# Rescheduling of the last block's top-k rounds, the bias construction, the V low-part split and the q_last copy on the vector engine around the prompt attention groups

A Trainium2 kernel in raw Bass, reviewed for correctness before it was run.

## The reference

~~~python
import jax, jax.numpy as jnp
from jax import lax
import numpy as np
D_MODEL = 2048
BATCH = 1
SEQ = 512
DEPTH = 1
DEC_BATCH = 8
DEC_SEQ = 8
PAST_LEN = 512
PAGE_SIZE = 128
N_HEADS = 8
HEAD_DIM = 128
D_ATT = N_HEADS * HEAD_DIM
N_KV_HEADS = 2
GROUP = N_HEADS // N_KV_HEADS
IDX_HEADS = 16
IDX_DIM = 64
TOPK_MAX = 256
D_CONV = 1024
CONV_WIDTH = 31
N_META = 16
Q_BLOCK = 128
N_BRANCH = 2
DEEPNORM_ALPHA = (2.0 * DEPTH) ** 0.25
DEEPNORM_BETA = (8.0 * DEPTH) ** -0.25
LN_EPS = 1e-5
NEG = -1e30
IN_SPLITS = (D_ATT, N_KV_HEADS * HEAD_DIM, N_KV_HEADS * HEAD_DIM, IDX_HEADS * IDX_DIM, IDX_DIM,
             IDX_HEADS, D_ATT, 2 * D_CONV, D_CONV, N_BRANCH * D_MODEL)
D_IN = sum(IN_SPLITS)
kernel_name = 'dsa_conformer_gated_hybrid_step'
def layer_norm(x, g, b):
    xf = x.astype(jnp.float32)
    mu = jnp.mean(xf, -1, keepdims=True)
    var = jnp.mean(jnp.square(xf - mu), -1, keepdims=True)
    return ((xf - mu) * lax.rsqrt(var + LN_EPS) * g.astype(jnp.float32) + b.astype(jnp.float32)).astype(x.dtype)
def alibi_slopes():
    return 2.0 ** (-8.0 * jnp.arange(1, N_HEADS + 1, dtype=jnp.float32) / N_HEADS)
def in_project(x, w_in, ln_idx_g, ln_idx_b):
    lead = x.shape[:-1]
    cuts = np.cumsum(IN_SPLITS)[:-1].tolist()
    q, k, v, iq, ik, iw, za, cu, zc, gt = jnp.split(x @ w_in, cuts, axis=-1)
    q = q.reshape(*lead, N_HEADS, HEAD_DIM)
    k = k.reshape(*lead, N_KV_HEADS, HEAD_DIM)
    v = v.reshape(*lead, N_KV_HEADS, HEAD_DIM)
    iq = iq.reshape(*lead, IDX_HEADS, IDX_DIM)
    ik = layer_norm(ik, ln_idx_g, ln_idx_b)
    ga, gb = jnp.split(cu, 2, axis=-1)
    u = ga * jax.nn.sigmoid(gb)
    gt = gt.reshape(*lead, N_BRANCH, D_MODEL)
    return q, k, v, iq, ik, iw, za, u, zc, gt
def indexer_scores(iq, iw, ik):
    s = jnp.einsum('bqhd,bkd->bqhk', iq, ik, preferred_element_type=jnp.float32) * (IDX_DIM ** -0.5)
    w = iw.astype(jnp.float32) * (IDX_HEADS ** -0.5)
    return jnp.einsum('bqhk,bqh->bqk', jax.nn.relu(s), w)
def sparse_attend(q, k_sel, v_sel, dist, valid):
    b, nq = q.shape[0], q.shape[1]
    qg = q.reshape(b, nq, N_KV_HEADS, GROUP, HEAD_DIM)
    logits = jnp.einsum('bqgrd,bqkgd->bqgrk', qg, k_sel, preferred_element_type=jnp.float32) * (HEAD_DIM ** -0.5)
    slopes = alibi_slopes().reshape(N_KV_HEADS, GROUP)
    logits = logits - slopes[None, None, :, :, None] * dist.astype(jnp.float32)[:, :, None, None, :]
    logits = jnp.where(valid[:, :, None, None, :], logits, NEG)
    p = jax.nn.softmax(logits, axis=-1)
    o = jnp.einsum('bqgrk,bqkgd->bqgrd', p.astype(v_sel.dtype), v_sel)
    return o.reshape(b, nq, D_ATT)
def depthwise_conv(u_ext, w_dw, b_dw):
    y = lax.conv_general_dilated(u_ext, w_dw[:, None, :].astype(u_ext.dtype), window_strides=(1,),
                                 padding='VALID', dimension_numbers=('NWC', 'WIO', 'NWC'),
                                 feature_group_count=D_CONV)
    return y + b_dw
def merge_and_norm(x, attn, za, c, zc, gt, ln_conv_g, ln_conv_b, w_att_out, w_conv_out, w_o, ln_post_g, ln_post_b):
    a_br = (attn * jax.nn.silu(za)) @ w_att_out
    c_br = (jax.nn.silu(layer_norm(c, ln_conv_g, ln_conv_b)) * jax.nn.silu(zc)) @ w_conv_out
    gate = jax.nn.sigmoid(gt.astype(jnp.float32)).astype(x.dtype)
    mixed = gate[..., 0, :] * a_br + gate[..., 1, :] * c_br
    return layer_norm(DEEPNORM_ALPHA * x + mixed @ w_o, ln_post_g, ln_post_b)
def setup_inputs(seed: int = 0) -> dict:
    key = jax.random.key(seed)
    ks = jax.random.split(key, 24)
    n_pages = PAST_LEN // PAGE_SIZE
    n_used = DEC_BATCH * n_pages
    n_phys = (n_used * 5 + 3) // 4
    f32 = jnp.float32
    nrm = lambda k, s: jax.random.normal(k, s, f32)
    page_table = jax.random.permutation(ks[6], n_phys)[:n_used].reshape(DEC_BATCH, n_pages).astype(jnp.int32)
    return {
        'x_prompt': nrm(ks[0], (BATCH, SEQ, D_MODEL)),
        'x_sample': nrm(ks[1], (DEC_BATCH, DEC_SEQ, D_MODEL)),
        'cache_k': nrm(ks[2], (n_phys, PAGE_SIZE, N_KV_HEADS, HEAD_DIM)),
        'cache_v': nrm(ks[3], (n_phys, PAGE_SIZE, N_KV_HEADS, HEAD_DIM)),
        'cache_idx_k': nrm(ks[4], (n_phys, PAGE_SIZE, IDX_DIM)),
        'state_conv': 0.5 * nrm(ks[5], (DEC_BATCH, CONV_WIDTH - 1, D_CONV)),
        'page_table': page_table,
        'meta_tokens': nrm(ks[7], (N_META, D_MODEL)),
        'w_in': nrm(ks[8], (D_MODEL, D_IN)) * D_MODEL ** -0.5,
        'ln_idx_g': 1.0 + 0.05 * nrm(ks[9], (IDX_DIM,)),
        'ln_idx_b': 0.02 * nrm(ks[10], (IDX_DIM,)),
        'w_dw': nrm(ks[11], (CONV_WIDTH, D_CONV)) * CONV_WIDTH ** -0.5,
        'b_dw': 0.02 * nrm(ks[12], (D_CONV,)),
        'ln_conv_g': 1.0 + 0.05 * nrm(ks[13], (D_CONV,)),
        'ln_conv_b': 0.02 * nrm(ks[14], (D_CONV,)),
        'w_att_out': nrm(ks[15], (D_ATT, D_MODEL)) * (D_ATT ** -0.5 * DEEPNORM_BETA),
        'w_conv_out': nrm(ks[16], (D_CONV, D_MODEL)) * (D_CONV ** -0.5 * DEEPNORM_BETA),
        'w_o': nrm(ks[17], (D_MODEL, D_MODEL)) * (D_MODEL ** -0.5 * DEEPNORM_BETA),
        'ln_post_g': 1.0 + 0.05 * nrm(ks[18], (D_MODEL,)),
        'ln_post_b': 0.02 * nrm(ks[19], (D_MODEL,)),
    }
def reference(x_prompt, x_sample, cache_k, cache_v, cache_idx_k, state_conv, page_table, meta_tokens,
              w_in, ln_idx_g, ln_idx_b, w_dw, b_dw, ln_conv_g, ln_conv_b, w_att_out, w_conv_out, w_o,
              ln_post_g, ln_post_b):
    B = x_prompt.shape[0]
    Lp = SEQ + N_META
    Lpad = -(-Lp // Q_BLOCK) * Q_BLOCK
    meta = jnp.broadcast_to(meta_tokens[None].astype(x_prompt.dtype), (B, N_META, D_MODEL))
    h = jnp.concatenate([meta, x_prompt, jnp.zeros((B, Lpad - Lp, D_MODEL), x_prompt.dtype)], axis=1)
    k_top_p = min(TOPK_MAX, SEQ // 4)
    pos = jnp.arange(Lpad)
    bidx = jnp.arange(B)[:, None, None]
    for _ in range(DEPTH):
        q, k, v, iq, ik, iw, za, u, zc, gt = in_project(h, w_in, ln_idx_g, ln_idx_b)
        def q_block(start):
            qb = lax.dynamic_slice_in_dim(q, start, Q_BLOCK, 1)
            iqb = lax.dynamic_slice_in_dim(iq, start, Q_BLOCK, 1)
            iwb = lax.dynamic_slice_in_dim(iw, start, Q_BLOCK, 1)
            qpos = start + jnp.arange(Q_BLOCK)
            sc = indexer_scores(iqb, iwb, ik)
            sc = jnp.where((pos[None, :] <= qpos[:, None])[None], sc, -jnp.inf)
            _, sel = lax.top_k(sc, k_top_p)
            valid = sel <= qpos[None, :, None]
            return sparse_attend(qb, k[bidx, sel], v[bidx, sel], qpos[None, :, None] - sel, valid)
        o_blocks = lax.map(q_block, jnp.arange(Lpad // Q_BLOCK) * Q_BLOCK)
        attn = jnp.transpose(o_blocks, (1, 0, 2, 3)).reshape(B, Lpad, D_ATT)
        u_ext = jnp.concatenate([jnp.zeros((B, CONV_WIDTH - 1, D_CONV), u.dtype), u], axis=1)
        c = depthwise_conv(u_ext, w_dw, b_dw)
        h_new = merge_and_norm(h, attn, za, c, zc, gt, ln_conv_g, ln_conv_b, w_att_out, w_conv_out, w_o,
                               ln_post_g, ln_post_b)
        k_prompt = k[:, :Lp]
        v_prompt = v[:, :Lp]
        idx_k_prompt = ik[:, :Lp]
        conv_prompt = u_ext[:, Lp:Lp + CONV_WIDTH - 1]
        h = h_new
    y_prompt = h[:, N_META:Lp]
    DB = x_sample.shape[0]
    L = PAST_LEN + DEC_SEQ
    k_top_s = min(TOPK_MAX, L // 4)
    qpos_s = PAST_LEN + jnp.arange(DEC_SEQ)
    bidx_s = jnp.arange(DB)[:, None, None]
    hs = x_sample
    for _ in range(DEPTH):
        q, k, v, iq, ik, iw, za, u, zc, gt = in_project(hs, w_in, ln_idx_g, ln_idx_b)
        ik_past = cache_idx_k[page_table].reshape(DB, PAST_LEN, IDX_DIM).astype(ik.dtype)
        ik_all = jnp.concatenate([ik_past, ik], axis=1)
        sc = indexer_scores(iq, iw, ik_all)
        sc = jnp.where((jnp.arange(L)[None, :] <= qpos_s[:, None])[None], sc, -jnp.inf)
        _, sel = lax.top_k(sc, k_top_s)
        valid = sel <= qpos_s[None, :, None]
        in_past = (sel < PAST_LEN)[..., None, None]
        sel_past = jnp.minimum(sel, PAST_LEN - 1)
        phys = page_table[bidx_s, sel_past // PAGE_SIZE]
        off = sel_past % PAGE_SIZE
        sel_new = jnp.clip(sel - PAST_LEN, 0, DEC_SEQ - 1)
        k_sel = jnp.where(in_past, cache_k[phys, off].astype(k.dtype), k[bidx_s, sel_new])
        v_sel = jnp.where(in_past, cache_v[phys, off].astype(v.dtype), v[bidx_s, sel_new])
        attn = sparse_attend(q, k_sel, v_sel, qpos_s[None, :, None] - sel, valid)
        u_ext = jnp.concatenate([state_conv.astype(u.dtype), u], axis=1)
        c = depthwise_conv(u_ext, w_dw, b_dw)
        hs_new = merge_and_norm(hs, attn, za, c, zc, gt, ln_conv_g, ln_conv_b, w_att_out, w_conv_out, w_o,
                                ln_post_g, ln_post_b)
        k_sample = k
        v_sample = v
        idx_k_sample = ik
        conv_sample = u_ext[:, DEC_SEQ:]
        hs = hs_new
    y_sample = hs
    return (y_prompt, y_sample, k_prompt, v_prompt, idx_k_prompt, conv_prompt,
            k_sample, v_sample, idx_k_sample, conv_sample)
_drawn_inputs = setup_inputs
def setup_inputs(seed=0):
    import zlib
    import numpy as np
    out = dict(_drawn_inputs(seed))
    spreads = {}
    factors = {'b_dw': 8.0, 'ln_conv_g': 8.0, 'ln_conv_b': 47.727, 'ln_post_b': 2.917, 'cache_k': 2.939}
    for name, (base, spread) in spreads.items():
        noise = np.random.default_rng([zlib.crc32(name.encode()), seed]).standard_normal(out[name].shape)
        drawn = base * np.exp(spread * noise) if base else spread * noise
        out[name] = __import__('jax').numpy.asarray(drawn.astype(out[name].dtype))
    for name, factor in factors.items():
        out[name] = (out[name] * factor).astype(out[name].dtype)
    return out
~~~

## The kernel before

This version passed the check below.

Parts that the change does not touch are left out, as marked.

~~~python
from contextlib import ExitStack
import concourse.bass as bass
import numpy as np
from concourse import mybir
F32 = mybir.dt.float32
F32R = mybir.dt.float32r
F16 = mybir.dt.float16
BF16 = mybir.dt.bfloat16
I32 = mybir.dt.int32
ALU = mybir.AluOpType
ACT = mybir.ActivationFunctionType
AX_X = mybir.AxisListType.X
ds = bass.ds
P = 128
D = 2048
SEQ = 512
META = 16
LP = SEQ + META
DB = 8
DS = 8
PAST = 512
PAGES = PAST // P
HEADS, DH, KVH = 8, 128, 2
GROUP = HEADS // KVH
IH, IDIM = 16, 64
DC = 1024
CW = 31
TAIL = CW - 1
ALPHA = 2.0 ** 0.25
EPS = 1e-5
TOK = LP + DB * DS
HALF = TOK // 2
OUTT = slice(META, TOK)
OUTW = TOK - META
OUTH = OUTW // 2
YROWS = [P, P, P, P, OUTW - 4 * P]
IQ0 = P
IQW = TOK - IQ0
KC = D // P
TILES = 5
ROWS = [P, P, P, P, TOK - 4 * P]
LAST = LP - 4 * P
SHALF = P // 2
SROWS = SHALF + LAST + DB // 2 * DS
LS = PAST + DS
CUT = dict(q=0, kv=1024, iq=1536, ik=2560, za=2640, ga=3664, gb=4688, zc=5712, gt=6736)
MASKED = -3.0e38
TAKEN = -3.4e38
BETWEEN = -3.2e38
FAR = -1.0e32
PAD = 8
TOP_P = min(256, SEQ // 4)
TOP_S = min(256, LS // 4)
EXT = TAIL + LP
UW = EXT + DB * (TAIL + DS)
N_KV, N_IK, N_IQ, N_Q, N_GT, N_ZA, N_CU, N_Z2, N_G2, N_BR, N_WO = 0, 4, 5, 13, 21, 45, 47, 71, 77, 85, 101
EXP_MASK = 127 << 23
EXP_ONE = 2.0 ** 23
SPLIT = 1024
MARGIN = 2
SCALE_UP = 2.0 ** (77 - MARGIN)
SCALE_DOWN = 2.0 ** (50 + MARGIN)
LATE_ROUNDS = 3
CHUNKS = 8
CU_STEP = 3
N_TAIL = N_G2 - 4
ZA_FIRST = N_CU - N_ZA
N_END = 117
C_OF = N_IQ
GT1 = N_ZA - N_GT
C_ID, C_TRI, C_DIV, C_SLOPE, C_PAD, C_NEW, C_DIV2, C_END = 0, 128, 256, 264, 267, 275, 291, 307
E_DIST, E_DIST4, E_END = 0, LP, 2 * LP
def shape_constants():
    c = np.zeros((P, C_END), np.float32)
    p = np.arange(P)
    c[:, C_ID:C_ID + P] = np.eye(P)
    c[:, C_TRI:C_TRI + P] = np.where(p[None, :] > p[:, None], MASKED, 0.0)
    c[:, C_DIV:C_DIV + DS] = (p[:, None] % DS) == np.arange(DS)[None, :]
    c[:, C_DIV2:C_DIV2 + LAST] = (p[:, None] % LAST) == np.arange(LAST)[None, :]
    for g in range(KVH):
        c[:, C_SLOPE + g] = 2.0 ** -(1.0 + g * GROUP + (p // DS) % GROUP)
    c[:, C_SLOPE + KVH] = 2.0 ** -(1.0 + p // LAST)
    c[:, C_PAD:C_PAD + PAD] = -MASKED
    c[LAST:, C_PAD + PAD - (TOP_S - TOP_P):C_PAD + PAD] = MASKED
    new = np.zeros((P, META), np.float32)
    for r in range(SROWS):
        seen = r + 1 if r < LAST else r % DS + 1
        new[r, seen:] = MASKED
    c[:, C_NEW:C_NEW + META] = new
    e = np.zeros((P, E_END), np.float32)
    k = np.arange(LP)
    e[:, E_DIST:E_DIST + LP] = k[None, :] - p[:, None]
    for r in range(SROWS):
        at = 4 * P + r if r < LAST else PAST + r % DS
        e[r, E_DIST4:E_DIST4 + LP] = k - at
    return c, e
# ... lines 97 to 111 left out
LANDED = landed_after()
def build(nc, x_prompt, x_sample, cache_k, cache_v, cache_idx_k, state_conv, page_table,
# ... lines 114 to 117 left out
    gates = nc.dram_tensor("gates_dram", [32, P, OUTW], F32)
    iw_dram = nc.dram_tensor("iw_dram", [ROWS[4], IH], F32)
    bias_dram = nc.dram_tensor("bias_dram", [SROWS, LP], F32)
# ... lines 121 to 123 left out
    XB = KC * TOK * 4
# ... lines 125 to 128 left out
    b_squares = at("b_squares", [P, 4, OUTW], BF16, XB + 8 * 4 * OUTW)
    y = at("y", [P, TILES, D], F32, 0)
    post_g = at("post_g", [P, D], F32, TILES * D * 4)
    post_b = at("post_b", [P, D], F32, (TILES + 1) * D * 4)
    w_extra = at("w_extra", [P, 2, D], F32R, (TILES + 2) * D * 4)
    W0 = 2 * XB
    BL = KC * P * 4
# ... lines 136 to 143 left out
    HB = 8 * TOK * 4
    xn = at("xn", [P, KC, TOK], F32, B0)
    qT = at("qT", [P, 8, TOK], F32, B0)
    iqT = at("iqT", [P, 8, TOK], F32, B0 + HB)
    zc = at("zc", [P, 8, TOK], F32, B0 + HB)
    vpage = at("vpage", [P, 4, PAGES, 2 * DH], F32, B0 + HB)
    dist_c = at("dist_c", [P, 2 * LP], F32, B0 + HB)
    idx_kT = at("idx_kT", [P, DB // 2, PAST], F32, B0 + HB + 4224)
# ... lines 152 to 160 left out
    w_last = at("w_last", [P, 2, SHALF], F32, R0 + 5760)
    kv = at("kv", [P, TILES, 2 * KVH * DH], F32, R0 + 7104)
    v_new = at("v_new", [DS, DB // 2, KVH * DH], F32, R0 + 7104)
    scores_s = at("scores_s", [P, KVH, LP], F32, R0 + 13120)
    S0 = R0 + 17344
# ... lines 166 to 169 left out
    scores = at("scores", [P, 2, LP], F32, S0 + 7264)
    ikiw = at("ikiw", [P, TILES, IDIM + IH], F32, S0 + 11488)
    tmp_gate = at("tmp_gate", [P, 2, OUTW], F32, S0 + 7264)
    pT = at("pT", [P, GROUP, 4 * P], F32, S0 + 12000)
    bias_s = at("bias_s", [P, LP], F32, S0 + 2048)
    p_hi = at("p_hi", [P, GROUP, 4 * P], F32R, S0 + 12000)
    p_lo = at("p_lo", [P, GROUP, 4 * P], F32R, B0 + HB)
    v_hi = at("v_hi", [P, 4, KVH * DH], F32R, B0 + HB + 8192)
    v_lo = at("v_lo", [P, 4, KVH * DH], F32R, B0 + HB + 12288)
    ikiwT = at("ikiwT", [IDIM + IH, TOK], F32, S0 + 17184)
    ikT2 = at("ikT2", [P, LP], F32, S0 + 15136)
    w_sel = at("w_sel", [P, DB, SHALF], F32, S0 + 17248)
    o_rows = at("o_rows", [P, KVH * DH], F32, R0 + 13120)
    q_last = at("q_last", [P, HEADS * LAST], F32, R0 + 4736)
    iq_new = at("iq_new", [P, DB // 2, 2, IH // 2 * DS], F32, S0 + 13088)
    q_new = at("q_new", [P, KVH, DB, GROUP * DS], F32, S0)
    pT_new = at("pT_new", [DS, 2, P], F32, R0 + 5248)
    U = at("U", [P, 8, UW], F32, R0)
# ... lines 188 to 201 left out
    pages = at("pages", [1, DB * PAGES], I32, M0 + 3360)
    ik_norm = at("ik_norm", [P, TILES, 2, IDIM], F32, M0 + 3488)
    few = at("few", [P, 2, LAST + DB // 2 * DS], F32, M0 + 3488 + 4096)
    probs = at("probs", [P, GROUP, 4 * P], F32, M0 + 3488)
# ... lines 206 to 211 left out
    tailT = at("tailT", [P, 8, TAIL + DB * DS], F32, M0 + 3488 + 4736)
    yst = at("yst", [P, TILES, 24], F32, M0 + 3488 + 4736)
    m_tmp = at("m_tmp", [P, 2, OUTW], F32, M0 + 3488)
    ident = cst[:, C_ID:C_ID + P]
# ... lines 216 to 222 left out
    wcol = small[:, 48:56]
    top8 = small[:, 56:64]
    neg_max = small[:, 88:96]
    exp_sum = small[:, 96:104]
# ... lines 227 to 243 left out
    with ExitStack() as ctx:
        ps_t = ctx.enter_context(nc.psum_tensor("ps", [P, 8 * 512], F32))
        ps = ps_t[:, :].rearrange("p (b n) -> p b n", b=8)
        def sem(name):
            return ctx.enter_context(nc.semaphore(name))
# ... lines 249 to 383 left out
        GROUPS = len(groups)
        S_LAST, O_LAST = GROUPS, GROUPS + 1
        S_NEW = [GROUPS + 2 + k for k in range(4)]
        O_NEW = [GROUPS + 4, GROUPS + 6]
        PAIRS = GT1 // 2
        assert PAIRS == O_NEW[1]
        HEAD_UNITS = 3 * IH
        STEPS = HEAD_UNITS // 2
# ... lines 392 to 394 left out
        UNITS_BY = [0, 8, 16, 23, 29, 35, 41, HEAD_UNITS]
# ... lines 396 to 400 left out
        PRODS = 2 + DB
        PROD_PAIRS = PRODS // 2
# ... lines 403 to 406 left out
        KV_BANKS = (1, 4, 6, 7, 3)
        Y_BANK = 4
        Y_ORDER = (0, 1, 4, 2, 3)
# ... lines 410 to 431 left out
        HALF_AT, SCALE_AT, INVERSE_AT, BACK_AT = 1, 2, 3, 4
# ... lines 433 to 436 left out
        def _(sp):
# ... lines 438 to 504 left out
            load_tile(N_Q, CUT["q"], N_Q % 2)
            sp.wait_ge(kv_ready, TILES)
            for t in range(4):
                for c, o in ((0, k_prompt), (1, v_prompt)):
                    sp.dma_start(o[0, t * P:(t + 1) * P].rearrange("t g d -> t (g d)"),
                                 kv[:, t, 256 * c:256 * c + 256]).then_inc(stored, 16)
                    stores[0] += 1
            for c, o, s in ((0, k_prompt, k_sample), (1, v_prompt, v_sample)):
                sp.dma_start(o[0, 4 * P:LP].rearrange("t g d -> t (g d)"),
                             kv[0:LAST, 4, 256 * c:256 * c + 256]).then_inc(stored, 16)
                sp.dma_start(s.rearrange("b t g d -> (b t) (g d)"),
                             kv[LAST:ROWS[4], 4, 256 * c:256 * c + 256]).then_inc(stored, 16)
                stores[0] += 2
            kv_stores = stores[0]
            sp.wait_ge(ik_ready, TILES)
            for t in range(4):
                sp.dma_start(idx_k_prompt[0, t * P:(t + 1) * P, :], ik_norm[:, t, 0, :]).then_inc(idx_stored, 16)
# ... lines 522 to 555 left out
            load_tiles(N_GT, 2 * (O_LAST + 1), CUT["gt"])
            sp.wait_ge(bias_ready, TILES)
            sp.wait_ge(o_out, GROUPS)
            load_pair_among(O_LAST + 1, load_v, 0)
# ... lines 560 to 640 left out
        def _(pool):
# ... lines 642 to 646 left out
            def split_lo(n, buf, width=KC * P):
                pool.wait_ge(hi_ready, n + 1)
                nc.gpsimd.tensor_tensor(wlo[:, buf, 0:width], raw[:, buf, 0:width],
                                        whi[:, buf, 0:width].bitcast(F32), ALU.subtract).then_inc(lo_ready, 1)
            for k in range(8):
                n, q = divmod(k, 4)
# ... lines 653 to 692 left out
            pool.wait_ge(hi_ready, N_Q + 3)
            nc.gpsimd.memset(qT[:, :, 0:META], 0.0).then_inc(q_cleared, 1)
            for n in range(N_Q + 3, N_GT):
                split_scaled(n, DH ** -0.5)
# ... lines 697 to 745 left out
            nc.gpsimd.tensor_tensor(w_extra[:, 1, :], raw[:, (N_END - 2) % 2, :], w_extra[:, 0, :].bitcast(F32),
                                    ALU.subtract).then_inc(lo_ready, 1)
            src, dst = (N_END - 1) % 2, N_END % 2
            for k in range(4):
# ... lines 750 to 754 left out
        def _(act):
# ... lines 756 to 866 left out
            next_hi(N_IQ + 1)
            for t in range(TILES):
                act.wait_ge(kv_out, t + 1)
                nc.scalar.activation(kv[0:ROWS[t], t, :], ps[0:ROWS[t], KV_BANKS[t], :], ACT.Copy).then_inc(kv_ready, 1)
            take_iq(1)
            next_hi(N_IQ + 2)
# ... lines 873 to 884 left out
            for q in range(8):
# ... lines 886 to 901 left out
                if q == PROD_PAIRS + 1:
                    act.wait_ge(sums_out, PRODS)
                    s4 = bias[0:SROWS, bias_at[4] + PAD:]
                    nc.scalar.activation(s4[:, 0:512], ps[0:SROWS, 6, :], ACT.Copy).then_inc(last_scored, 1)
                    nc.scalar.activation(s4[:, 512:], ps[0:SROWS, 7, P:P + LAST], ACT.Copy).then_inc(last_scored, 1)
                if q == 7:
                    nc.scalar.activation(v_hi[:, :, :], kv[:, 0:4, KVH * DH:], ACT.Copy).then_inc(v_hi_ready, 1)
                tile_done(n)
                nc.scalar.activation(flat(qT, q), tile_ps(q % 2), ACT.Copy, scale=back(n)).then_inc(tile_taken, 1)
            def take_gate(i, b):
                if i:
# ... lines 913 to 940 left out
            def store_biases():
                act.wait_ge(bias_ready, TILES)
                act.dma_start(bias_dram[:, :], bias[0:SROWS, bias_at[4] + PAD:bias_at[4] + PAD + LP]
                              ).then_inc(bias_stored, 16)
            def load_biases_last():
                act.wait_ge(bias_stored, 16)
                act.dma_start(bias_s[:, :],
                              bias_dram[0:LAST, :].rearrange("(o t) c -> o t c", o=1).broadcast_to([HEADS, LAST, LP])
                              ).then_inc(bias_here, 16)
            def load_biases(half):
                for b in range(4):
                    r0 = score_row(4 * half + b)
                    act.dma_start(bias_s[32 * b:32 * b + 32, 0:LS],
                                  bias_dram[r0:r0 + DS, 0:LS].rearrange("(o t) c -> o t c", o=1
                                                                        ).broadcast_to([GROUP, DS, LS])
                                  ).then_inc(bias_here, 16)
            def exps(s):
                if s < GROUPS:
                    n = (groups[s][0] + 1) * P
                    for j, (h, count, k, off) in enumerate(units(s)):
                        act.wait_ge(max_ready, count + 1)
                        nc.scalar.activation(probs[:, k, off:off + n], probs[:, k, off:off + n], ACT.Exp,
                                             bias=neg_max[:, j:j + 1], accum_out=exp_sum[:, j:j + 1]
                                             ).then_inc(exp_ready, 1)
                if s == S_LAST:
                    act.wait_ge(last_max, 1)
                    nc.scalar.activation(probs_last[:, :], probs_last[:, :], ACT.Exp, bias=neg_max[:, 0:1],
                                         accum_out=exp_sum[:, 0:1]).then_inc(last_exp, 1)
                if s in (S_NEW[1], S_NEW[3]):
                    half = S_NEW.index(s) // 2
                    for g in range(KVH):
                        act.wait_ge(s_max, 2 * half + g + 1)
                        nc.scalar.activation(scores_s[:, g, 0:LS], scores_s[:, g, 0:LS], ACT.Exp,
                                             bias=neg_max[:, g:g + 1], accum_out=exp_sum[:, g:g + 1]).then_inc(s_exp, 1)
            for s in range(PAIRS):
                before_pair(s)
                for b in range(2):
                    n = N_GT + 2 * s + b
                    next_hi(n)
                    if b == 1:
                        exps(s)
                        if s == 1:
                            store_biases()
                        if s == GROUPS - 1:
                            load_biases_last()
                        if s == S_LAST:
                            load_biases(0)
                        if s == S_NEW[1]:
                            load_biases(1)
                    tile_done(n)
                    take_gate(s, b)
            before_pair(PAIRS)
            next_hi(N_ZA)
            for t in gate_stored:
                act.wait_ge(t, 16 * PAIRS)
            act.wait_ge(s_o_out, 2)
            def take_za(j, b, back):
                s = j % 2
                if j >= 2:
                    act.wait_ge(za_used, j - 1)
                nc.scalar.activation(flat(tmp_lin, s), tile_ps(b), ACT.Copy, scale=back)
                nc.scalar.activation(flat(tmp_tanh, s), tile_ps(b), ACT.Tanh, scale=back).then_inc(tile_taken, 1)
            def take_ga(j, b, back):
                if j == 0:
                    act.wait_ge(state_taken, 4)
                row = U[:, j, :]
                nc.scalar.activation(row[:, TAIL:TAIL + HALF], ps[:, 2 * b, 0:HALF], ACT.Copy, scale=back)
                nc.scalar.activation(row[:, TAIL + HALF:EXT], ps[:, 2 * b + 1, 0:LP - HALF], ACT.Copy, scale=back)
                nc.scalar.activation(sample_cols(U, j)[:, :, TAIL:],
                                     ps[:, 2 * b + 1, LP - HALF:HALF].rearrange("p (b t) -> p b t", b=DB),
                                     ACT.Copy, scale=back).then_inc(tile_taken, 1)
            def take_gb(j, b, back):
                nc.scalar.activation(pairs(zc[:, j, :]), tile_ps(b, HALF), ACT.Tanh, scale=back).then_inc(tile_taken, 1)
            def take_zc(j, b, back):
                act.wait_ge(tailT_ready, j + 1)
# ... lines 1016 to 1032 left out
            for n in range(N_ZA, N_G2):
                if n > N_ZA:
                    next_hi(n)
                if n in (N_TAIL - 2, N_TAIL - 1):
                    square_part(qT, n - N_TAIL + 2, 0)
                if n in (N_TAIL + 1, N_TAIL + 2):
                    act.wait_ge(x_scale_ready, 2)
                    high_part(qT, 4 * (n - N_TAIL - 1), 4 * (n - N_TAIL), a_scale)
                if n == N_TAIL:
                    act.wait_ge(tail_out, 1)
# ... lines 1043 to 1102 left out
            for r in range(16):
# ... lines 1104 to 1116 left out
                if r == 1:
                    act.wait_ge(y_here, 16 * TILES)
                for t in {1: (0, 1), 2: (2, 3), 3: (4,)}.get(r, ()):
                    rows = YROWS[t]
                    nc.scalar.mul(y[0:rows, t, :], y[0:rows, t, :], ALPHA).then_inc(y_scaled, 1)
            for i, t in enumerate(Y_ORDER):
                rows = YROWS[t]
                act.wait_ge(y_var, i + 1)
                nc.scalar.activation(y_rstd[0:rows, t:t + 1], ymv[0:rows, 1:2], ACT.Sqrt).then_inc(y_std, 1)
        @block.vector
        def _(dve):
# ... lines 1128 to 1135 left out
            for k in range(KC):
                dve.wait_ge(xhi_ready, k + 1)
                nc.vector.tensor_tensor(xlo[:, k, :], xn[:, k, :], xhi[:, k, :].bitcast(F32), ALU.subtract
                                        ).then_inc(xlo_ready, 1)
            link(nc.vector.memset(ones16[:, :], 1.0))
# ... lines 1141 to 1148 left out
            for k in range(KC):
                dve.wait_ge(xhi_ready, KC + k + 1)
                nc.vector.scalar_tensor_tensor(x16[:, k, 1, :], xn[:, k, :], x_scale, x16[:, k, 0, :],
                                               ALU.mult, ALU.subtract).then_inc(xlo_ready, 1)
            dve.wait_ge(ikiw_ready, 2)
            dve.wait_ge(dw_here, 16 * 3)
            for t in range(TILES):
                r = ROWS[t]
                link(nc.vector.bn_stats(st[0:r, 6 * t:6 * t + 6], ikiw[0:r, t, 0:IDIM]))
# ... lines 1158 to 1161 left out
            link(nc.vector.reciprocal(rs, rs))
            for t in range(TILES):
                r = ROWS[t]
                a = ik_norm[0:r, t, 0, :]
                link(nc.vector.tensor_scalar(a, ikiw[0:r, t, 0:IDIM], mv[0:r, 2 * t:2 * t + 1], rs[0:r, t:t + 1],
                                             ALU.subtract, ALU.mult))
                link(nc.vector.tensor_tensor(a, a, idx_gb[0:r, 0, :], ALU.mult))
                link(nc.vector.tensor_tensor(a, a, idx_gb[0:r, 1, :], ALU.add))
                nc.vector.tensor_copy(ik_norm[0:r, t, 1, :], a).then_inc(ik_ready, 1)
            link(nc.vector.memset(w_sel[:, :, :], 0.0))
            link(nc.vector.memset(w_last[:, :, :], 0.0))
            def sc(i):
                rows = P if i < 4 else SROWS
                return bias[0:rows, bias_at[i]:bias_at[i] + bias_w[i]]
            def gather(j):
                nc.vector.tensor_copy(iq_last[:, LAST * j:LAST * (j + 1)], iqT[:, j, 4 * P:LP])
# ... lines 1178 to 1182 left out
                ins.then_inc(iq_new_ready, 1)
            for u, (h, i) in enumerate(head_units):
                src = relus[:, u % 8, 0:(i + 1) * P]
                w = ikiw[:, i, IDIM + h:IDIM + h + 1]
                dve.wait_ge(relu_ready, u + 1)
                if h == 0:
                    nc.vector.tensor_scalar(sc(i), src, w, None, ALU.mult).then_inc(relu_used, 1)
                else:
                    dve.wait_ge(relu_used, head_units.index((h - 1, i)) + 1)
                    nc.vector.scalar_tensor_tensor(sc(i), src, w, sc(i), ALU.mult, ALU.add).then_inc(relu_used, 1)
                if i == 3 and h % 2:
                    gather(h // 2)
            dve.wait_ge(wcol_here, 16 * (IH + IH // 2))
            for b in range(DB):
                c0 = score_row(b) % SHALF
                nc.vector.tensor_scalar(w_sel[:, b, c0:c0 + DS], cst[:, C_DIV:C_DIV + DS],
                                        wcol[:, b:b + 1], None, ALU.mult).then_inc(wsel_ready, 1)
            for par in range(2):
                nc.vector.tensor_scalar(w_last[:, par, 0:LAST], cst[:, C_DIV2:C_DIV2 + LAST],
                                        wcol_last[:, par:par + 1], None, ALU.mult).then_inc(wsel_ready, 1)
            dve.wait_ge(relu_used, HEAD_UNITS)
            for i in range(1, 4):
                link(nc.vector.tensor_tensor(sc(i)[:, i * P:(i + 1) * P], sc(i)[:, i * P:(i + 1) * P],
                                             cst[:, C_TRI:C_TRI + P], ALU.add))
            link(nc.vector.tensor_copy(sc(4)[:, 0:PAD], cst[0:SROWS, C_PAD:C_PAD + PAD]))
            def bias_of(i):
                rows = P if i < 4 else SROWS
                s = sc(i) if i < 4 else sc(4)[:, PAD:]
                n = bias_w[i] if i < 4 else LP
                link(nc.vector.tensor_scalar(s, s, BETWEEN, FAR, ALU.is_ge, ALU.mult))
                dist = dist_c[0:rows, 0:n] if i < 4 else dist_c[0:rows, LP:LP + n]
                nc.vector.scalar_tensor_tensor(s, dist, float(-i * P) if i < 4 else 0.0, s, ALU.add, ALU.add
                                               ).then_inc(bias_ready, 1)
            done = [0]
            def take_out(i, rounds):
                rows = P if i < 4 else SROWS
                with dve.Fori(0, rounds) as r:
                    nc.vector.max(top8[0:rows, :], sc(i)).then_inc(topk_step, 1)
                    dve.wait_ge(topk_step, done[0] + 1 + r * 2)
                    nc.vector.memset(wait_carrier, 0.0)
                    nc.vector.match_replace(sc(i), top8[0:rows, :], sc(i), TAKEN).then_inc(topk_step, 1)
                    dve.wait_ge(topk_step, done[0] + 2 + r * 2)
                done[0] += 2 * rounds
            for i, rounds in ((1, TOP_P // 8), (2, TOP_P // 8), (3, TOP_P // 8), (4, (TOP_S + 6) // 8 - LATE_ROUNDS)):
                rows = P if i < 4 else SROWS
                if i == 4:
                    dve.wait_ge(consts2_here, 16)
                    link(nc.vector.tensor_scalar(sc(0), cst[:, C_TRI:C_TRI + P], 1e-6, None, ALU.mult))
                    nc.vector.tensor_tensor(sc(0), sc(0), dist_c[:, 0:P], ALU.add).then_inc(bias_ready, 1)
                    dve.wait_ge(last_scored, 2)
                    s4, odd = bias[0:LAST, bias_at[4] + PAD:], ps[SHALF:SHALF + LAST, 6:8, :]
                    nc.vector.tensor_tensor(s4[:, 0:512], s4[:, 0:512], odd[:, 0, :], ALU.add).then_inc(last_added, 1)
                    nc.vector.tensor_tensor(s4[:, 512:], s4[:, 512:], odd[:, 1, P:P + LAST], ALU.add
                                            ).then_inc(last_added, 1)
                    dve.wait_ge(last_added, 2)
                    link(nc.vector.tensor_tensor(sc(4)[:, PAD + 4 * P:], sc(4)[:, PAD + 4 * P:],
                                                 cst[0:SROWS, C_NEW:C_NEW + META], ALU.add))
                take_out(i, rounds)
            dve.wait_ge(bias_ready, 1)
            dve.wait_ge(tile_taken, N_GT - C_OF + 2)
            nc.vector.tensor_copy(q_last[:, :].rearrange("p (h t) -> p h t", h=HEADS), qT[:, :, 4 * P:LP]
                                  ).then_inc(q_last_ready, 1)
            dve.wait_ge(v_hi_ready, 1)
            nc.vector.tensor_tensor(v_lo[:, :, :], kv[:, 0:4, KVH * DH:], v_hi[:, :, :].bitcast(F32), ALU.subtract
                                    ).then_inc(v_lo_ready, 1)
            for s in range(GROUPS + 1):
                if s >= 1:
                    i, h0, nh = groups[s - 1]
                    for k in range(4):
                        dve.wait_ge(pT_ready, 4 * (s - 1) + k + 1)
                        a, hi, lo = ps[:, 4 + k, :], p_hi[:, k, :], p_lo[:, k, :]
                        if nh == 8:
                            a, hi, lo = [t.rearrange("p (u t) -> p u t", u=2)[:, :, 0:(i + 1) * P] for t in (a, hi, lo)]
                        else:
                            a, hi, lo = [t[:, 0:(i + 1) * P] for t in (a, hi, lo)]
                        nc.vector.tensor_tensor(lo, a, hi.bitcast(F32), ALU.subtract).then_inc(p_lo_ready, 1)
                    dve.wait_ge(o_out, s)
                    nc.vector.tensor_copy(qT[:, h0:h0 + nh, i * P:(i + 1) * P],
                                          ps_t[:, 4 * 512:4 * 512 + nh * P].rearrange("p (r t) -> p r t", r=nh)
                                          ).then_inc(o_taken, 1)
                if s == GROUPS:
                    break
                i = groups[s][0]
                n = (i + 1) * P
                for j, (h, count, k, off) in enumerate(units(s)):
                    t = probs[:, k, off:off + n]
                    dve.wait_ge(logits_out, 4 * s + k + 1)
                    link(nc.vector.scalar_tensor_tensor(t, sc(i)[:, 0:n], 2.0 ** -(h + 1.0),
                                                        ps[:, 4 + (k + 2) % 4, off:off + n], ALU.mult, ALU.add))
                    nc.vector.tensor_reduce(neg_max[:, j:j + 1], t, AX_X, ALU.max, negate=True).then_inc(max_ready, 1)
                for j, (h, count, k, off) in enumerate(units(s)):
                    t = probs[:, k, off:off + n]
                    dve.wait_ge(exp_ready, count + 1)
                    link(nc.vector.reciprocal(inv_sum[:, j:j + 1], exp_sum[:, j:j + 1]))
                    nc.vector.tensor_scalar(t, t, inv_sum[:, j:j + 1], None, ALU.mult).then_inc(probs_ready, 1)
                if s == 0:
                    for k in range(1, 4):
                        bias_of(k)
                    take_out(4, LATE_ROUNDS)
                    bias_of(4)
                    dve.wait_ge(bias_ready, TILES)
            dve.wait_ge(bias_here, 16)
            dve.wait_ge(last_logits, 1)
            link(nc.vector.scalar_tensor_tensor(probs_last[:, :], bias_s[:, :],
                                                cst[:, C_SLOPE + KVH:C_SLOPE + KVH + 1],
                                                ps_t[:, 5 * 512:5 * 512 + LP], ALU.mult, ALU.add))
            nc.vector.tensor_reduce(neg_max[:, 0:1], probs_last[:, :], AX_X, ALU.max, negate=True
                                    ).then_inc(last_max, 1)
            dve.wait_ge(last_exp, 1)
            link(nc.vector.reciprocal(inv_sum[:, 0:1], exp_sum[:, 0:1]))
            nc.vector.tensor_scalar(probs_last[:, :], probs_last[:, :], inv_sum[:, 0:1], None, ALU.mult
                                    ).then_inc(last_probs, 1)
            dve.wait_ge(last_o_out, 1)
            nc.vector.tensor_copy(qT[:, :, 4 * P:LP], ps[:, 7, 0:P].rearrange("p (h t) -> p h t", h=HEADS)
                                  ).then_inc(last_o_taken, 1)
            for h in range(HEADS):
                r = h % GROUP
                nc.vector.tensor_copy(q_new[:, h // GROUP, :, DS * r:DS * r + DS],
                                      qT[:, h, LP:TOK].rearrange("p (b t) -> p b t", b=DB)).then_inc(q_new_ready, 1)
            def rows_taken(half):
                dve.wait_ge(s_o_out, half + 1)
                nc.vector.tensor_copy(o_rows[:, :], ps[:, 7, 0:KVH * DH]).then_inc(s_o_rows, 1)
            def outputs_taken(half):
                dve.wait_ge(s_o_turned, half + 1)
                for g in range(KVH):
                    at0 = LP + 32 * half
                    link(nc.vector.tensor_copy(
                        qT[:, 4 * g:4 * g + 4, at0:at0 + 32].rearrange("p r (b t) -> p r b t", b=4),
                        ps[:, 7, g * P:(g + 1) * P].rearrange("p (b r t) -> p r b t", b=4, r=4)))
                dve.sem_inc(s_o_taken, 1)
            for half in range(2):
                dve.wait_ge(bias_here, 16 * (1 + 4 * (half + 1)))
                if half:
                    outputs_taken(0)
                dve.wait_ge(s_logits, 8 * half + 8)
                for g in range(KVH):
# ... lines 1319 to 1321 left out
                    link(nc.vector.scalar_tensor_tensor(scores_s[:, g, PAST:LS], bias_s[:, PAST:LS], slope,
                                                        ps[:, 6, DS * g:DS * g + DS], ALU.mult, ALU.add))
                    nc.vector.tensor_reduce(neg_max[:, g:g + 1], scores_s[:, g, 0:LS], AX_X, ALU.max, negate=True
                                            ).then_inc(s_max, 1)
                for g in range(KVH):
# ... lines 1327 to 1343 left out
            TAPS = 4
            PER = TAPS + 2 * CW
            with dve.Fori(0, 8) as j:
                row = U[:, ds(j, 1), :].rearrange("p a w -> p (a w)")
                new = sample_cols(U, j)
# ... lines 1349 to 1388 left out
            def low_part(src, k0, scale):
                for k in range(k0, k0 + 8):
                    dve.wait_ge(xhi_ready, 2 * KC + k + 1)
                    nc.vector.scalar_tensor_tensor(b16[:, k, 1, :], src[:, k - k0, OUTT], scale, b16[:, k, 0, :],
                                                   ALU.mult, ALU.subtract).then_inc(xlo_ready, 1)
            dve.wait_ge(x_norm_here, 2)
            branch_scale(a_norm, a_scale, a_back)
            dve.sem_inc(x_scale_ready, 1)
            def dev(j):
                first, second = U[:, j, TAIL + META:TAIL + META + OUTH], U[:, j, TAIL + META + OUTH:EXT]
                link(nc.vector.tensor_tensor(first, first, ps[:, 6, 0:OUTH], ALU.subtract))
                link(nc.vector.tensor_tensor(second, second, ps[:, 7, 0:SEQ - OUTH], ALU.subtract))
                link(nc.vector.tensor_tensor(sample_cols(U, j)[:, :, TAIL:], sample_cols(U, j)[:, :, TAIL:],
                                             ps[:, 7, SEQ - OUTH:OUTH].rearrange("p (b t) -> p b t", b=DB),
                                             ALU.subtract))
            def branch_input(j):
                dve.wait_ge(tanh_ready, j + 1)
# ... lines 1406 to 1420 left out
            dve.sem_inc(sq_ready, 1)
            low_part(qT, 0, a_scale)
            dve.wait_ge(var_out, 1)
            nc.vector.tensor_scalar(c_sum[:, OUTT].rearrange("p (h t) -> p h t", h=2), ps[:, 4:6, 0:OUTH], EPS, None,
# ... lines 1425 to 1441 left out
            def low_mixed(j):
# ... lines 1443 to 1445 left out
                nc.vector.scalar_tensor_tensor(mlo[:, j, :], m_tmp[:, j % 2, 0:SEQ], back,
                                               mhi[:, j, 0:SEQ].bitcast(F32), ALU.mult, ALU.subtract
                                               ).then_inc(mlo_ready, 1)
                nc.vector.scalar_tensor_tensor(mboth[:, j, DB * DS:], m_tmp[:, j % 2, SEQ:], back,
# ... lines 1450 to 1469 left out
            for n in range(4):
                for i, t in enumerate(Y_ORDER if n == 3 else range(TILES)):
# ... lines 1472 to 1482 left out
                    nc.vector.scalar_tensor_tensor(dst, ps[0:r, (Y_BANK + t) % 8, :], 0.5, dst, ALU.mult, ALU.add
                                                   ).then_inc(y_taken, 1)
                    dve.wait_ge(y_taken, TILES * (n + 1) + i + 1)
                    link(nc.vector.bn_stats(yst[0:r, t, 6 * n:6 * n + 6], dst))
                    if n == 3:
# ... lines 1488 to 1502 left out
        def _(pe):
# ... lines 1504 to 1649 left out
            one_tile(N_IQ, 1, t0=IQ0, width=IQW)
            pe.wait_ge(kv_ready, TILES)
            pe.wait_ge(ik_ready, TILES)
            for t in range(4):
                ins = nc.tensor.transpose(ps[:, 7, t * P:t * P + P],
# ... lines 1655 to 1699 left out
            for q in range(8):
# ... lines 1701 to 1719 left out
                if q == 0:
                    pe.wait_ge(relu_ready, max(u + 1 for u in range(HEAD_UNITS) if unit_bank[u] == 1))
                one_tile(N_Q + q - q % 2, q % 2)
            pe.wait_ge(q_cleared, 1)
# ... lines 1724 to 1755 left out
            def within_pair(s):
                if 1 <= s <= GROUPS:
                    i, h0, nh = groups[s - 1]
                    pe.wait_ge(v_lo_ready, 1)
                    pe.wait_ge(p_lo_ready, 4 * s)
                    turned_p = [a[:, :, :].rearrange("p k (u t) -> p (k u) t", u=nh // 4) for a in (p_hi, p_lo)]
# ... lines 1762 to 1779 left out
                if s == S_LAST:
                    pe.wait_ge(q_last_ready, 1)
                    pe.wait_ge(o_taken, GROUPS - 1)
                    for g in range(KVH):
# ... lines 1784 to 1812 left out
                if s in S_NEW:
                    k = S_NEW.index(s)
                    if k == 0:
                        pe.wait_ge(last_o_taken, 1)
                        pe.wait_ge(q_new_ready, HEADS)
                    pe.wait_ge(kTs_here, 16 * PAGES * 4 * (k + 1))
                    logits_new(k)
# ... lines 1820 to 1896 left out
INS = ["x_prompt", "x_sample", "cache_k", "cache_v", "cache_idx_k", "state_conv", "page_table",
       "w_in", "ln_idx_g", "ln_idx_b", "w_dw", "b_dw", "ln_conv_g", "ln_conv_b", "w_att_out", "w_conv_out", "w_o",
       "ln_post_g", "ln_post_b"]
OUTS = [(1, SEQ, D), (DB, DS, D), (1, LP, KVH, DH), (1, LP, KVH, DH), (1, LP, IDIM), (1, TAIL, DC),
        (DB, DS, KVH, DH), (DB, DS, KVH, DH), (DB, DS, IDIM), (DB, TAIL, DC)]
def kernel(**inputs):
# ... lines 1903 to 1921 left out
    for name, a in arrays.items():
        args.append(nc.dram_tensor(name, a.shape, _mybir.dt.from_np(a.dtype), kind="ExternalInput").ap())
    for i, shape in enumerate(OUTS):
        args.append(nc.dram_tensor(f"out_{i}_dram", shape, _mybir.dt.float32, kind="ExternalOutput").ap())
# ... lines 1926 to 1929 left out
~~~

## The change

The change drops the `LATE_ROUNDS` split, so the vector engine runs all 17 top-k rounds of the last score block in one loop before the attention groups start. Work not needed for the first group moves behind it. `v_lo` and the bias of block 1 are made at the end of group 0, and the biases of blocks 2 to 4 and `q_last` at the end of group 1. The scalar engine's bias store moves from pair 1 to pair 2 to follow the later biases.

~~~diff
--- before.py
+++ after.py
@@ -59,9 +59,8 @@
 SPLIT = 1024
 MARGIN = 2
 SCALE_UP = 2.0 ** (77 - MARGIN)
 SCALE_DOWN = 2.0 ** (50 + MARGIN)
-LATE_ROUNDS = 3
 CHUNKS = 8
 CU_STEP = 3
 N_TAIL = N_G2 - 4
 ZA_FIRST = N_CU - N_ZA
@@ -978,9 +977,9 @@
                     n = N_GT + 2 * s + b
                     next_hi(n)
                     if b == 1:
                         exps(s)
-                        if s == 1:
+                        if s == 2:
                             store_biases()
                         if s == GROUPS - 1:
                             load_biases_last()
                         if s == S_LAST:
@@ -1212,19 +1211,10 @@
                 link(nc.vector.tensor_scalar(s, s, BETWEEN, FAR, ALU.is_ge, ALU.mult))
                 dist = dist_c[0:rows, 0:n] if i < 4 else dist_c[0:rows, LP:LP + n]
                 nc.vector.scalar_tensor_tensor(s, dist, float(-i * P) if i < 4 else 0.0, s, ALU.add, ALU.add
                                                ).then_inc(bias_ready, 1)
-            done = [0]
-            def take_out(i, rounds):
-                rows = P if i < 4 else SROWS
-                with dve.Fori(0, rounds) as r:
-                    nc.vector.max(top8[0:rows, :], sc(i)).then_inc(topk_step, 1)
-                    dve.wait_ge(topk_step, done[0] + 1 + r * 2)
-                    nc.vector.memset(wait_carrier, 0.0)
-                    nc.vector.match_replace(sc(i), top8[0:rows, :], sc(i), TAKEN).then_inc(topk_step, 1)
-                    dve.wait_ge(topk_step, done[0] + 2 + r * 2)
-                done[0] += 2 * rounds
-            for i, rounds in ((1, TOP_P // 8), (2, TOP_P // 8), (3, TOP_P // 8), (4, (TOP_S + 6) // 8 - LATE_ROUNDS)):
+            done = 0
+            for i, rounds in ((1, TOP_P // 8), (2, TOP_P // 8), (3, TOP_P // 8), (4, (TOP_S + 6) // 8)):
                 rows = P if i < 4 else SROWS
                 if i == 4:
                     dve.wait_ge(consts2_here, 16)
                     link(nc.vector.tensor_scalar(sc(0), cst[:, C_TRI:C_TRI + P], 1e-6, None, ALU.mult))
@@ -1236,16 +1226,17 @@
                                             ).then_inc(last_added, 1)
                     dve.wait_ge(last_added, 2)
                     link(nc.vector.tensor_tensor(sc(4)[:, PAD + 4 * P:], sc(4)[:, PAD + 4 * P:],
                                                  cst[0:SROWS, C_NEW:C_NEW + META], ALU.add))
-                take_out(i, rounds)
+                with dve.Fori(0, rounds) as r:
+                    nc.vector.max(top8[0:rows, :], sc(i)).then_inc(topk_step, 1)
+                    dve.wait_ge(topk_step, done + 1 + r * 2)
+                    nc.vector.memset(wait_carrier, 0.0)
+                    nc.vector.match_replace(sc(i), top8[0:rows, :], sc(i), TAKEN).then_inc(topk_step, 1)
+                    dve.wait_ge(topk_step, done + 2 + r * 2)
+                done += 2 * rounds
             dve.wait_ge(bias_ready, 1)
             dve.wait_ge(tile_taken, N_GT - C_OF + 2)
-            nc.vector.tensor_copy(q_last[:, :].rearrange("p (h t) -> p h t", h=HEADS), qT[:, :, 4 * P:LP]
-                                  ).then_inc(q_last_ready, 1)
-            dve.wait_ge(v_hi_ready, 1)
-            nc.vector.tensor_tensor(v_lo[:, :, :], kv[:, 0:4, KVH * DH:], v_hi[:, :, :].bitcast(F32), ALU.subtract
-                                    ).then_inc(v_lo_ready, 1)
             for s in range(GROUPS + 1):
                 if s >= 1:
                     i, h0, nh = groups[s - 1]
                     for k in range(4):
@@ -1275,13 +1266,19 @@
                     dve.wait_ge(exp_ready, count + 1)
                     link(nc.vector.reciprocal(inv_sum[:, j:j + 1], exp_sum[:, j:j + 1]))
                     nc.vector.tensor_scalar(t, t, inv_sum[:, j:j + 1], None, ALU.mult).then_inc(probs_ready, 1)
                 if s == 0:
-                    for k in range(1, 4):
+                    dve.wait_ge(v_hi_ready, 1)
+                    nc.vector.tensor_tensor(v_lo[:, :, :], kv[:, 0:4, KVH * DH:], v_hi[:, :, :].bitcast(F32),
+                                            ALU.subtract).then_inc(v_lo_ready, 1)
+                    bias_of(1)
+                    dve.wait_ge(bias_ready, 2)
+                if s == 1:
+                    for k in range(2, TILES):
                         bias_of(k)
-                    take_out(4, LATE_ROUNDS)
-                    bias_of(4)
                     dve.wait_ge(bias_ready, TILES)
+                    nc.vector.tensor_copy(q_last[:, :].rearrange("p (h t) -> p h t", h=HEADS), qT[:, :, 4 * P:LP]
+                                          ).then_inc(q_last_ready, 1)
             dve.wait_ge(bias_here, 16)
             dve.wait_ge(last_logits, 1)
             link(nc.vector.scalar_tensor_tensor(probs_last[:, :], bias_s[:, :],
                                                 cst[:, C_SLOPE + KVH:C_SLOPE + KVH + 1],
~~~

## The check

The check is the build for the chip, then a run in the instruction-level simulator with its race detector on. The run must end, and the outputs must be finite and agree with the reference within bounds. The ways it can end:

A. it passes
B. a data race: two accesses to the same memory (SBUF, PSUM or DRAM) that nothing orders, a PSUM bank conflict among them
C. a semaphore race: a wait that different increments can meet, or an increment or clear that is not ordered with a wait and can change what the wait sees
D. deadlock or hang: instructions wait on each other for ever, whether the build finds the cycle, the simulator stops, or the run times out
E. NaN or inf turns up in an output or on the way
F. wrong values: finite, but they differ from the reference by more than the check allows
G. a read of memory that was never written or still holds another tile's data, or an access out of bounds
H. the build refuses the kernel: no space, an operand or instruction that the hardware rules do not allow, or a check of the builder such as low-precision accumulation
I. the chip stops the program with an error

## The review, before the run

**Group order.** `assert PAIRS == O_NEW[1]` with `PAIRS = (45 - 21) // 2 = 12` gives GROUPS = 6. Group 0 must be block 0, because only `bias_ready` 1 precedes it. The `nh == 8` branch packs two heads per 512 columns, so it fits blocks 0 and 1. Blocks 2 and 3 then take two groups each. On that order block 1's bias is ready for s = 1 and block 2's for s = 2.

**Top-k counts.** The rounds are 16, 16, 16 and (130 + 6) // 8 = 17, and `done` runs 0, 32, 64, 96. Inside each Fori the waits are `done + 1 + r * 2` and `done + 2 + r * 2`, with two increments per trip. This is safe.

**bias_ready.** It reaches 1 from block 0, 2 at the end of s = 0 and 5 at the end of s = 1. `store_biases` at s = 2 follows `exps(2)`, whose `max_ready` waits are met only after the vector engine has left s = 1. SP waits for the same 5 later. No cycle is visible.

**v_lo.** PE waits `v_lo_ready` 1 in `within_pair(1)`. The vector engine supplies it at the end of s = 0 and needs group 0's logits and exps and `v_hi_ready` 1 for that. `kv` is not reused until `v_new`, `scores_s` and `o_rows`, which come after the groups. Safe.

**q_last.** It is read at S_LAST = 6 behind `q_last_ready`. Its source `qT[:, :, 4 * P:LP]` is first overwritten after `last_o_out`, and group outputs go to columns below 4·P. Safe.

**dist_c, the least trusted place.** Two declarations share one address:
`dist_c = at("dist_c", [P, 2 * LP], F32, B0 + HB)`
`p_lo = at("p_lo", [P, GROUP, 4 * P], F32R, B0 + HB)`
`dist_c` occupies bytes 0 to 4224 from that base, and `p_lo` occupies bytes 0 to 8192.

The vector engine first writes `p_lo` at the top of iteration s = 1, for group 0: `nc.vector.tensor_tensor(lo, a, hi.bitcast(F32), ALU.subtract)`. Before the change every `bias_of` ran at the end of s = 0, so the table was dead by then. Now `bias_of(2)`, `bias_of(3)` and `bias_of(4)` run at the end of s = 1 and read `dist_c` after that write. No line reloads the table.

For block 0 each `k` writes float elements 512k + 0..127 and 512k + 256..383.
- The first table (elements 0..527) loses key columns 0..127, 256..383 and 512..527.
- The second table (from element 528) loses columns 0..111, 240..367 and 496..527.

Those entries now hold probability residuals, which are close to zero.

In block 2, a selected key in columns 256..383 should get bias k − p − 256, between 0 and −127 on the causal side. It gets about −256. With slope 1/2 for head 0 that is up to 128 logits of error on the nearest keys, so the softmax moves to other keys. Block 3 loses the same columns. Block 4, which carries the last 16 prompt rows and all sample rows, reads near 0 in place of distances of several hundred for its early keys. `y_prompt` and `y_sample` are both affected.

**Race or wrong values.** The `p_lo` write increments `p_lo_ready`, PE waits for it before its matmuls, and the vector engine waits `o_out` >= 1 before going on to the bias reads. The write and the read are therefore ordered, and the race detector has nothing to report. The next `p_lo` write, at s = 2, follows `dve.wait_ge(bias_ready, TILES)`.

**NaN or unwritten memory.** The residuals are finite, the bytes are written, and the buffers are plain address aliases. The run should end with finite outputs. The hi/lo splits throughout the kernel suggest tight bounds, and this error is far larger than rounding.

**Build.** No new operand forms or allocations appear, and no use of `LATE_ROUNDS` remains in the code shown.

Chances: A 4%, B 4%, C 1%, D 2%, E 1%, F 86%, G 1%, H 1%, I 0%.
Forecast: F

## The result

The version read memory that it had not written, or went out of bounds.

~~~text
RuntimeError: Attempt to read data for sbuf tensor dist_c_70 (id: 27) accessed memory that's potentially conflicting with
  - p_lo_92 (line 122, 
~~~

## The repair

A later version passed the same check. Against the failing version:

~~~diff
--- before.py
+++ after.py
@@ -972,19 +972,19 @@
                         nc.scalar.activation(scores_s[:, g, 0:LS], scores_s[:, g, 0:LS], ACT.Exp,
                                              bias=neg_max[:, g:g + 1], accum_out=exp_sum[:, g:g + 1]).then_inc(s_exp, 1)
             for s in range(PAIRS):
                 before_pair(s)
                 for b in range(2):
                     n = N_GT + 2 * s + b
                     next_hi(n)
                     if b == 1:
                         exps(s)
-                        if s == 2:
+                        if s == 1:
                             store_biases()
                         if s == GROUPS - 1:
                             load_biases_last()
                         if s == S_LAST:
                             load_biases(0)
                         if s == S_NEW[1]:
                             load_biases(1)
                     tile_done(n)
                     take_gate(s, b)
@@ -1241,18 +1241,24 @@
                     i, h0, nh = groups[s - 1]
                     for k in range(4):
                         dve.wait_ge(pT_ready, 4 * (s - 1) + k + 1)
                         a, hi, lo = ps[:, 4 + k, :], p_hi[:, k, :], p_lo[:, k, :]
                         if nh == 8:
                             a, hi, lo = [t.rearrange("p (u t) -> p u t", u=2)[:, :, 0:(i + 1) * P] for t in (a, hi, lo)]
                         else:
                             a, hi, lo = [t[:, 0:(i + 1) * P] for t in (a, hi, lo)]
                         nc.vector.tensor_tensor(lo, a, hi.bitcast(F32), ALU.subtract).then_inc(p_lo_ready, 1)
+                    if s == 1:
+                        dve.wait_ge(v_hi_ready, 1)
+                        nc.vector.tensor_tensor(v_lo[:, :, :], kv[:, 0:4, KVH * DH:], v_hi[:, :, :].bitcast(F32),
+                                                ALU.subtract).then_inc(v_lo_ready, 1)
+                        nc.vector.tensor_copy(q_last[:, :].rearrange("p (h t) -> p h t", h=HEADS), qT[:, :, 4 * P:LP]
+                                              ).then_inc(q_last_ready, 1)
                     dve.wait_ge(o_out, s)
                     nc.vector.tensor_copy(qT[:, h0:h0 + nh, i * P:(i + 1) * P],
                                           ps_t[:, 4 * 512:4 * 512 + nh * P].rearrange("p (r t) -> p r t", r=nh)
                                           ).then_inc(o_taken, 1)
                 if s == GROUPS:
                     break
                 i = groups[s][0]
                 n = (i + 1) * P
                 for j, (h, count, k, off) in enumerate(units(s)):
@@ -1261,29 +1267,21 @@
                     link(nc.vector.scalar_tensor_tensor(t, sc(i)[:, 0:n], 2.0 ** -(h + 1.0),
                                                         ps[:, 4 + (k + 2) % 4, off:off + n], ALU.mult, ALU.add))
                     nc.vector.tensor_reduce(neg_max[:, j:j + 1], t, AX_X, ALU.max, negate=True).then_inc(max_ready, 1)
                 for j, (h, count, k, off) in enumerate(units(s)):
                     t = probs[:, k, off:off + n]
                     dve.wait_ge(exp_ready, count + 1)
                     link(nc.vector.reciprocal(inv_sum[:, j:j + 1], exp_sum[:, j:j + 1]))
                     nc.vector.tensor_scalar(t, t, inv_sum[:, j:j + 1], None, ALU.mult).then_inc(probs_ready, 1)
                 if s == 0:
-                    dve.wait_ge(v_hi_ready, 1)
-                    nc.vector.tensor_tensor(v_lo[:, :, :], kv[:, 0:4, KVH * DH:], v_hi[:, :, :].bitcast(F32),
-                                            ALU.subtract).then_inc(v_lo_ready, 1)
-                    bias_of(1)
-                    dve.wait_ge(bias_ready, 2)
-                if s == 1:
-                    for k in range(2, TILES):
+                    for k in range(1, TILES):
                         bias_of(k)
                     dve.wait_ge(bias_ready, TILES)
-                    nc.vector.tensor_copy(q_last[:, :].rearrange("p (h t) -> p h t", h=HEADS), qT[:, :, 4 * P:LP]
-                                          ).then_inc(q_last_ready, 1)
             dve.wait_ge(bias_here, 16)
             dve.wait_ge(last_logits, 1)
             link(nc.vector.scalar_tensor_tensor(probs_last[:, :], bias_s[:, :],
                                                 cst[:, C_SLOPE + KVH:C_SLOPE + KVH + 1],
                                                 ps_t[:, 5 * 512:5 * 512 + LP], ALU.mult, ALU.add))
             nc.vector.tensor_reduce(neg_max[:, 0:1], probs_last[:, :], AX_X, ALU.max, negate=True
                                     ).then_inc(last_max, 1)
             dve.wait_ge(last_exp, 1)
             link(nc.vector.reciprocal(inv_sum[:, 0:1], exp_sum[:, 0:1]))
~~~

## Which parts matter

Each of these was run through the same check:

- only the part of the repair at lines 981 to 981 (from `if s == 2:`) of the failing version: read memory that it had not written, or went out of bounds, as before
- only the part of the repair at lines 1250 to 1250 (from `dve.wait_ge(o_out, s)`) of the failing version: failed with a data race ("RaceCondition: Single-core race (core 0) / READ(v_lo_94) without proper synchronization with prior op WRITE(v_lo_94) which is DVE instruction #415, but this READ is only synchronized with DVE instructions through #414. / Prior Instruction I-6489 : DVE TensorTensor wait:S[v_hi_ready]>=1 out=[dt.float32r@v_lo_94_set:[[1024, 128], [1, 1024]]] in=[dt.float32@kv_81_set+256:[[2560, 128], [512, 4], [1, 256]], dt.float32@v_hi_93_set:[[1024, 128], [1, 1024]]] op=AluOpType.subtract  update:S[v_lo_ready]++1")
- only the part of the repair at lines 1270 to 1280 (from `dve.wait_ge(v_hi_ready, 1)`) of the failing version: deadlocked ("DeadlockException: Deadlock detected! / simulate(): machine quiescent with 42 timeline(s) still parked — deadlock: /   core 0 I-10588: parked on SemWait { wait: SyncWait { sync_type: semaphore, id: 180, ant_name: Some("v_lo_ready"), wait_mode: sem_ge_imm, wait_value: Some(1), wait_reg: None }, receive_overhead_ns: 12 }")
- the repair without its part at lines 981 to 981 (from `if s == 2:`) of the failing version: passed the check
- the repair without its part at lines 1250 to 1250 (from `dve.wait_ge(o_out, s)`) of the failing version: deadlocked ("DeadlockException: Deadlock detected! / simulate(): machine quiescent with 42 timeline(s) still parked — deadlock: /   core 0 I-10588: parked on SemWait { wait: SyncWait { sync_type: semaphore, id: 180, ant_name: Some("v_lo_ready"), wait_mode: sem_ge_imm, wait_value: Some(1), wait_reg: None }, receive_overhead_ns: 12 }")
- the repair without its part at lines 1270 to 1280 (from `dve.wait_ge(v_hi_ready, 1)`) of the failing version: failed with a data race ("RaceCondition: Single-core race (core 0) / READ(v_lo_94) without proper synchronization with prior op WRITE(v_lo_94) which is DVE instruction #415, but this READ is only synchronized with DVE instructions through #414. / Prior Instruction I-6489 : DVE TensorTensor wait:S[v_hi_ready]>=1 out=[dt.float32r@v_lo_94_set:[[1024, 128], [1, 1024]]] in=[dt.float32@kv_81_set+256:[[2560, 128], [512, 4], [1, 256]], dt.float32@v_hi_93_set:[[1024, 128], [1, 1024]]] op=AluOpType.subtract  update:S[v_lo_ready]++1")

## Why

**The fault.** Two declarations name the same SBUF bytes:
`dist_c = at("dist_c", [P, 2 * LP], F32, B0 + HB)`
`p_lo = at("p_lo", [P, GROUP, 4 * P], F32R, B0 + HB)`

From that base `dist_c` covers bytes 0 to 4223 of each partition (2 · 528 floats). `p_lo` covers bytes 0 to 8191.

`p_lo` is first written at the top of iteration s = 1 of the vector engine's group loop, by `nc.vector.tensor_tensor(lo, a, hi.bitcast(F32), ALU.subtract)`. For k = 0 that write starts at byte 0. For block 0 it covers at least bytes 0 to 511, whether `nh` is 8 or 4.

The change then adds, at the end of the same iteration, `if s == 1:` with `for k in range(2, TILES): bias_of(k)`. `bias_of(2)` reads `dist_c[0:rows, 0:n]` from byte 0. No line shown loads the table again, so the bytes belong to `p_lo` by then.

The simulator refuses the read by name: `sbuf tensor dist_c_70 (id: 27) accessed memory that's potentially conflicting with` `p_lo_92`. The message, as far as it is printed, does not name the instruction. In code order the first candidate is the second instruction of `bias_of(2)`.

Before the change all of `bias_of(1)` to `bias_of(4)` ran at the end of s = 0, ahead of the first `p_lo` write. That version passed.

**What removes it.** The operative line is `for k in range(1, TILES):` under `if s == 0:`, with the `if s == 1:` block removed. Every `dist_c` read again precedes the first `p_lo` write. This is a cure and not a silencing, because the table is read while it still holds distances.

The same hunk also deletes the `v_lo` split and the `q_last` copy from their places, so the insertion at line 1250 has to restore them. The partial runs show this:
- With 1270–1280 and without 1250, the only shown `then_inc(v_lo_ready, 1)` is gone. The program stops on the `v_lo_ready` wait with no `dist_c` message. In code order the bias reads at the end of s = 0 come before the vector engine's wait on `o_out`.
- With 1250 and without 1270–1280, `v_lo` is written twice. PE's `pe.wait_ge(v_lo_ready, 1)` is met by the first write and leaves the second unordered with the read. The detector reports `READ(v_lo_94)`.

That deadlock and that race come from cutting the repair in half. Neither is a fault of the failing version.

**What has nothing to do with it.** Line 981 (`if s == 2:` against `if s == 1:`) is unrelated. Alone it leaves the same failure, and the repair without it passes. Merging the top-k rounds and dropping `LATE_ROUNDS` stays in the passing version.

A smaller candidate for a repair would move only `bias_of(2)` to `bias_of(4)` back to the end of s = 0 and leave `v_lo` and `q_last` where the failing version has them (not run).

**Not settled.** No run shows whether `q_last` at the end of s = 1 would have passed. The run stopped at the refused read, so no output of the overwritten table was ever compared.

## On a chip

Very likely harm: the same two address lines hold on a chip, so `bias_of(2)` to `bias_of(4)` would take probability residuals as key distances in the overwritten columns and give wrong but finite attention, with no error raised by anything shown. This rests on the code alone; no chip run is shown.

## The review in hindsight

The review named the cause exactly: the shared base address, the first `p_lo` write at the top of s = 1, the bias reads at its end, and no reload. Its overlap ranges agree with the declared shapes, given `nh == 8` for group 0, which the printed code does not show directly.

It chose F where the result was G. The step that went wrong is "The residuals are finite, the bytes are written, and the buffers are plain address aliases. The run should end with finite outputs." That assumed the simulator follows bytes only as written or unwritten. It also follows which tensor owns them and refuses a vector engine read of SBUF through another name. The two `at(...)` calls give separately named tensors, so the read through `dist_c` after a write through `p_lo` is such a read. It comes well before any output comparison. Having placed the stale read, the review should have given G the weight it gave F; it gave 1%.

It was right that write and read are ordered; the run reported no race on them before it stopped. It was also right that the new `v_lo` place and the later `store_biases` were not the fault.

## What to carry to other kernels

When work is moved later, list every buffer it reads and find each other tensor declared over any part of the same address range; unless the buffer is filled again in between, check that the last read still precedes the alias's next write to those bytes. Correct semaphores do not help: here the overwrite and the read were ordered, and the data was already gone. In this simulator a vector engine read through one SBUF tensor's name of bytes that another tensor has since written is refused at the read, so such a fault shows as a bad read before it can show as wrong values. When a producer is moved, delete it at the old place and add it at the new one together: half of the move gave a deadlock, the other half a race.
